# Layer-0 mixer reworked: pool projection split off into its own stream units and steps, normalisation folded into a diagonal matmul transpose, c broadcast by DMA, start-up loads spread over two queues

A Trainium2 kernel in Tile, reviewed for correctness before it was run.

## The reference

~~~python
import jax, jax.numpy as jnp
from jax import lax
import numpy as np
D_MODEL = 1024
BATCH = 1
SEQ = 256
DEPTH = 2
HEAD_DIM = 64
ATTN_WIDTH = D_MODEL // 2
ATTN_HEADS = ATTN_WIDTH // HEAD_DIM
POOL_WIDTH = D_MODEL - ATTN_WIDTH
POOL_WINDOWS = (2, 4, 8, 16)
POOL_GROUPS = len(POOL_WINDOWS)
POOL_GROUP_DIM = POOL_WIDTH // POOL_GROUPS
MIX_WIDTH = ATTN_WIDTH + POOL_WIDTH
IN_WIDTH = 3 * ATTN_WIDTH + POOL_WIDTH
MOBA_BLOCK = 256
MOBA_TOP_K = 3
Q_CHUNK = 32
ROPE_THETA = 500000.0
ROT_DIM = HEAD_DIM // 4
D_FF = ((8 * D_MODEL // 3 + 255) // 256) * 256
CONV_WIDTH = 3
NORM_EPS = 1e-6
NEG_INF = -1e30
kernel_name = "hybrid_moba_pool_convffn_adaln"
def rms_norm(x, gain):
    xf = x.astype(jnp.float32)
    y = xf * lax.rsqrt(jnp.mean(xf * xf, axis=-1, keepdims=True) + NORM_EPS)
    return (y * gain.astype(jnp.float32)).astype(x.dtype)
def partial_rotary(x, cos, sin):
    half = ROT_DIM // 2
    x1 = x[..., :half]
    x2 = x[..., half:ROT_DIM]
    return jnp.concatenate([x1 * cos - x2 * sin, x2 * cos + x1 * sin, x[..., ROT_DIM:]], axis=-1)
def moba_attention(q, k, v):
    b, h, s, d = q.shape
    nb = -(-s // MOBA_BLOCK)
    pad = nb * MOBA_BLOCK - s
    kb = jnp.pad(k, ((0, 0), (0, 0), (0, pad), (0, 0))).reshape(b, h, nb, MOBA_BLOCK, d)
    vb = jnp.pad(v, ((0, 0), (0, 0), (0, pad), (0, 0))).reshape(b, h, nb, MOBA_BLOCK, d)
    kmean = jnp.mean(kb.astype(jnp.float32), axis=3)
    pos = jnp.arange(s)
    qblk = pos // MOBA_BLOCK
    gate = jnp.einsum('bhsd,bhnd->bhsn', q.astype(jnp.float32), kmean)
    past = jnp.arange(nb)[None, :] < qblk[:, None]
    gate = jnp.where(past, gate, NEG_INF)
    k_sel = min(MOBA_TOP_K, nb)
    _, top_idx = lax.top_k(gate, k_sel)
    top_valid = top_idx < qblk[:, None]
    own = jnp.broadcast_to(qblk[None, None, :, None], (b, h, s, 1))
    sel = jnp.concatenate([top_idx.astype(jnp.int32), own.astype(jnp.int32)], axis=-1)
    slot_valid = jnp.concatenate([top_valid, jnp.ones((b, h, s, 1), dtype=bool)], axis=-1)
    nc = s // Q_CHUNK
    def to_chunks(a):
        return jnp.moveaxis(a.reshape(b, h, nc, Q_CHUNK, *a.shape[3:]), 2, 0)
    bi = jnp.arange(b)[:, None, None, None]
    hi = jnp.arange(h)[None, :, None, None]
    offs = jnp.arange(MOBA_BLOCK)
    scale = d ** -0.5
    def chunk_fn(args):
        qc, selc, validc, tc = args
        kg = kb[bi, hi, selc]
        vg = vb[bi, hi, selc]
        sc = jnp.einsum('bhcd,bhcnkd->bhcnk', qc, kg).astype(jnp.float32) * scale
        kpos = selc[..., None] * MOBA_BLOCK + offs
        mask = validc[..., None] & (kpos <= tc[None, None, :, None, None])
        sc = jnp.where(mask, sc, NEG_INF)
        p = jax.nn.softmax(sc.reshape(b, h, Q_CHUNK, -1), axis=-1).reshape(sc.shape)
        return jnp.einsum('bhcnk,bhcnkd->bhcd', p.astype(vg.dtype), vg)
    out = lax.map(chunk_fn, (to_chunks(q), to_chunks(sel), to_chunks(slot_valid),
                             pos.reshape(nc, Q_CHUNK)))
    return jnp.moveaxis(out, 0, 2).reshape(b, h, s, d)
def multiscale_pool(p, w_pool, pool_scale):
    b, s, _ = p.shape
    pf = p.astype(jnp.float32)
    cs = jnp.pad(jnp.cumsum(pf, axis=1), ((0, 0), (1, 0), (0, 0)))
    t = jnp.arange(s)
    outs = []
    for g, w in enumerate(POOL_WINDOWS):
        sl = slice(g * POOL_GROUP_DIM, (g + 1) * POOL_GROUP_DIM)
        cg = cs[:, :, sl]
        lower = jnp.pad(cg[:, :s + 1 - w], ((0, 0), (w - 1, 0), (0, 0)))
        count = jnp.minimum(t + 1, w).astype(jnp.float32)[None, :, None]
        outs.append((cg[:, 1:] - lower) / count - pf[:, :, sl])
    pooled = jnp.stack(outs, axis=2).astype(p.dtype)
    y = jnp.einsum('bsgc,gce->bsge', pooled, w_pool).reshape(b, s, POOL_WIDTH)
    return y * pool_scale
def conv_glu_ffn(h, w_up, conv_w, conv_b, w_down):
    u = h @ w_up
    s = u.shape[1]
    up = jnp.pad(u, ((0, 0), (CONV_WIDTH - 1, 0), (0, 0)))
    uc = conv_b + conv_w[0] * up[:, 0:s]
    for j in range(1, CONV_WIDTH):
        uc = uc + conv_w[j] * up[:, j:j + s]
    a, g = jnp.split(uc, 2, axis=-1)
    return (jax.nn.silu(a) * g) @ w_down
def setup_inputs(seed: int = 0) -> dict:
    key = jax.random.key(seed)
    ks = jax.random.split(key, 20)
    f32 = jnp.float32
    L, D = DEPTH, D_MODEL
    def nrm(k, shape, fan_in):
        return jax.random.normal(k, shape, f32) * (fan_in ** -0.5)
    def gain(k, shape):
        return 1.0 + 0.05 * jax.random.normal(k, shape, f32)
    return {
        "x": jax.random.normal(ks[0], (BATCH, SEQ, D), f32),
        "c": jax.random.normal(ks[1], (BATCH, D), f32),
        "w_ada": nrm(ks[2], (L, D, 6 * D), D),
        "b_ada": 0.02 * jax.random.normal(ks[3], (L, 6 * D), f32),
        "g_pre_mix": gain(ks[4], (L, D)),
        "w_in": nrm(ks[5], (L, D, IN_WIDTH), D),
        "w_pool": nrm(ks[6], (L, POOL_GROUPS, POOL_GROUP_DIM, POOL_GROUP_DIM), POOL_GROUP_DIM),
        "pool_scale": gain(ks[7], (L, POOL_WIDTH)),
        "attn_out_gain": gain(ks[8], (L, ATTN_WIDTH)),
        "pool_out_gain": gain(ks[9], (L, POOL_WIDTH)),
        "w_out": nrm(ks[10], (L, MIX_WIDTH, D), MIX_WIDTH),
        "g_post_mix": gain(ks[11], (L, D)),
        "g_pre_ffn": gain(ks[12], (L, D)),
        "w_up": nrm(ks[13], (L, D, 2 * D_FF), D),
        "conv_w": nrm(ks[14], (L, CONV_WIDTH, 2 * D_FF), CONV_WIDTH),
        "conv_b": 0.02 * jax.random.normal(ks[15], (L, 2 * D_FF), f32),
        "w_down": nrm(ks[16], (L, D_FF, D), D_FF),
        "g_post_ffn": gain(ks[17], (L, D)),
    }
def reference(x, c, w_ada, b_ada, g_pre_mix, w_in, w_pool, pool_scale, attn_out_gain,
              pool_out_gain, w_out, g_post_mix, g_pre_ffn, w_up, conv_w, conv_b, w_down,
              g_post_ffn):
    b, s, _ = x.shape
    pos = jnp.arange(s, dtype=jnp.float32)
    inv_freq = jnp.power(jnp.float32(ROPE_THETA),
                         -jnp.arange(0, ROT_DIM, 2, dtype=jnp.float32) / ROT_DIM)
    ang = pos[:, None] * inv_freq[None, :]
    cos = jnp.cos(ang).astype(x.dtype)
    sin = jnp.sin(ang).astype(x.dtype)
    c_act = jax.nn.silu(c)
    def heads(t):
        return t.reshape(b, s, ATTN_HEADS, HEAD_DIM).transpose(0, 2, 1, 3)
    for l in range(DEPTH):
        mod = c_act @ w_ada[l] + b_ada[l]
        sh1, sc1, gt1, sh2, sc2, gt2 = jnp.split(mod, 6, axis=-1)
        h = rms_norm(x, g_pre_mix[l]) * (1.0 + sc1[:, None]) + sh1[:, None]
        z = h @ w_in[l]
        q = z[..., 0:ATTN_WIDTH]
        k = z[..., ATTN_WIDTH:2 * ATTN_WIDTH]
        v = z[..., 2 * ATTN_WIDTH:3 * ATTN_WIDTH]
        pz = z[..., 3 * ATTN_WIDTH:]
        qh = partial_rotary(heads(q), cos, sin)
        kh = partial_rotary(heads(k), cos, sin)
        ao = moba_attention(qh, kh, heads(v)).transpose(0, 2, 1, 3).reshape(b, s, ATTN_WIDTH)
        po = multiscale_pool(pz, w_pool[l], pool_scale[l])
        merged = jnp.concatenate([rms_norm(ao, attn_out_gain[l]),
                                  rms_norm(po, pool_out_gain[l])], axis=-1)
        y = merged @ w_out[l]
        x = x + gt1[:, None] * rms_norm(y, g_post_mix[l])
        h = rms_norm(x, g_pre_ffn[l]) * (1.0 + sc2[:, None]) + sh2[:, None]
        y = conv_glu_ffn(h, w_up[l], conv_w[l], conv_b[l], w_down[l])
        x = x + gt2[:, None] * rms_norm(y, g_post_ffn[l])
    return x
_drawn_inputs = setup_inputs
def setup_inputs(seed=0):
    import zlib
    import numpy as np
    out = dict(_drawn_inputs(seed))
    spreads = {}
    factors = {'conv_b': 4.15}
    for name, (base, spread) in spreads.items():
        noise = np.random.default_rng([zlib.crc32(name.encode()), seed]).standard_normal(out[name].shape)
        drawn = base * np.exp(spread * noise) if base else spread * noise
        out[name] = __import__('jax').numpy.asarray(drawn.astype(out[name].dtype))
    for name, factor in factors.items():
        out[name] = (out[name] * factor).astype(out[name].dtype)
    return out
~~~

## The kernel before

This version passed the check below.

~~~python
from contextlib import ExitStack
import numpy as np
import concourse.bass as bass
import concourse.tile as tile
from concourse import mybir
from concourse._compat import with_exitstack
F32 = mybir.dt.float32
F32R = mybir.dt.float32r
AF = mybir.ActivationFunctionType
OP = mybir.AluOpType
PSUM = bass.MemoryType.PSUM
L, S, D, FF, H = 2, 256, 1024, 2816, 8
NK = D // 128
NJ = FF // 128
EPS = 1e-6
RAW_BUFS = 4
PART_BUFS = 8
LEAD = 6
ACT_BUFS = 13
DEFER = 6
LAG = 2
W4_BUFS = 7
ORDER = [
    "ah2 gp0 kq0 gp1 sc0 kq1 gp2 sc1 gp3 sc2 pc pt0 pt1 sr wi ah4 at0 ah6 tr0 at1 sc3 tr1 wp ah8 s20 pt2 "
    "at2 ah6 pt3 tr2 wo0 at3 as gt s21 wo1 tr3 s23 wo2 ps s22 wo3",
    "kq0 ph0 sc1 ph1 ah4 sc0 ph2 ph3 pt0 kq1 at0 s20 sr tr0 pt1 sc2 sc3 at1 tr1 wo0 pt3 pc wi pt2 s22 wp "
    "at2 tr2 wo1 at3 s21 as tr3 gt wo2 ps wo3 s23",
]
V_BADA, V_GPREM, V_GPREF, V_GPOSTM, V_GPOSTF = 0, 48, 56, 64, 72
T_ROPE, T_WIN, T_N = 384, 448, 448 + 4 * 272
V_AGAIN, V_PGAIN, V_PSC, V_CW, V_CB, V_N = 80, 84, 88, 92, 224, 268
class Stream:
    def __init__(self, nc, pool):
        self.nc, self.pool = nc, pool
        self.units, self.tiles, self.done, self.slots = [], [], [], []
        self.parts, self.queue, self.used = [], [], 0
        self.loaded = 0
    def load(self, dst, src):
        self.add(src, dst)
        self.done[-1] = True
    def add(self, src, n, cuts=()):
        i = len(self.units)
        self.units.append((src, n))
        self.done.append(False)
        for j, (a, b) in enumerate(cuts):
            self.cut(i, a, b, j == len(cuts) - 1)
        return i
    def cut(self, i, a, b, last):
        self.queue.append((i, a, b, last))
    def pump(self):
        while self.loaded < len(self.units):
            src, n = self.units[self.loaded]
            t = None
            if not isinstance(n, int):
                self.nc.sync.dma_start(n, src)
            elif len(self.slots) < RAW_BUFS or self.done[self.slots[-RAW_BUFS]]:
                t = self.pool.tile([128, 2048], F32, tag="raw", name="raw", bufs=RAW_BUFS)
                self.nc.sync.dma_start(t[:, :n], src)
                self.slots.append(self.loaded)
            else:
                return
            self.tiles.append(t)
            self.loaded += 1
    def raw(self, i):
        self.pump()
        return self.tiles[i]
    def free(self, i):
        self.done[i] = True
        self.pump()
    def ahead(self, n=LEAD):
        nc = self.nc
        while len(self.parts) < min(self.used + min(n, PART_BUFS), len(self.queue)):
            i, a, b, last = self.queue[len(self.parts)]
            self.pump()
            if i >= self.loaded:
                break
            src = self.raw(i)[:, a:b]
            hi = self.pool.tile([128, 1024], F32R, tag="hi", name="hi", bufs=PART_BUFS)
            lo = self.pool.tile([128, 1024], F32R, tag="lo", name="lo", bufs=PART_BUFS)
            nc.scalar.copy(hi[:, :b - a], src)
            nc.vector.tensor_sub(lo[:, :b - a], src, hi[:, :b - a].bitcast(F32))
            self.parts.append((hi, lo))
            if last:
                self.free(i)
    def part(self, k=0):
        self.ahead(k + 1)
        return self.parts[self.used + k]
    def use(self):
        self.used += 1
@with_exitstack
def trunk(ctx: ExitStack, tc: tile.TileContext, x, c, ct, vec, ident_d, tab_d, w_a1, w_gt, w_s2, w_g2,
          w_in0, w_qkv, w_pz, w_pool, w_out, w_up, w_down, out):
    nc = tc.nc
    cst = ctx.enter_context(tc.tile_pool(name="cst", bufs=1))
    wp = ctx.enter_context(tc.tile_pool(name="wp", bufs=1))
    wk = ctx.enter_context(tc.tile_pool(name="wk", bufs=1))
    pp = ctx.enter_context(tc.tile_pool(name="pp", bufs=1, space=PSUM))
    st = Stream(nc, wp)
    def mm3(o, lh, ll, rh, rl, start, stop):
        nc.tensor.matmul(o, lh, rh, start=start, stop=False, skip_group_check=True)
        nc.tensor.matmul(o, lh, rl, start=False, stop=False, skip_group_check=True)
        nc.tensor.matmul(o, ll, rh, start=False, stop=stop, skip_group_check=True)
    def bank(tag, name):
        return pp.tile([128, 512], F32, tag=tag, name=name, bufs=4)
    def w4(name):
        return wk.tile([128, 1024], F32, tag="w4", name=name, bufs=W4_BUFS)
    def w2(name):
        return wk.tile([128, 512], F32, tag="w2", name=name, bufs=3)
    def small(n, name, bufs=4):
        return wk.tile([128, n], F32, tag=name, name=name, bufs=bufs)
    def act_parts(name):
        return (wk.tile([128, S], F32R, tag="ah", name=name + "h", bufs=ACT_BUFS),
                wk.tile([128, S], F32R, tag="al", name=name + "l", bufs=ACT_BUFS))
    cbc = cst.tile([128, D], F32, name="cbc")
    ctt = cst.tile([128, NK], F32, name="ctt")
    vecs = cst.tile([128, L, V_N], F32, name="vecs")
    xt = [cst.tile([128, D], F32, name=f"x{b}") for b in range(2)]
    ident = cst.tile([128, 128], F32, name="ident")
    tab = cst.tile([128, T_N], F32, name="tab")
    mask = tab[:, 0:384]
    ones = cst.tile([128, 1], F32, name="ones")
    powc = cst.tile([128, 2], F32, name="powc")
    dummy = cst.tile([128, 1], F32, name="dummy")
    mod = [cst.tile([128, 48], F32, name=f"mod{l}") for l in range(L)]
    coef = [cst.tile([128, 32], F32, name=f"coef{l}") for l in range(L)]
    wpool = [cst.tile([128, 4, 128], F32, name=f"wpool{l}") for l in range(L)]
    A1, GT, A2, G2, WD = {}, {}, {}, {}, {}
    half2 = [(0, 1024), (1024, 2048)]
    def add_a1(l, j):
        A1[l, j] = st.add(w_a1[l, j], 2048)
    def by_half(src):
        return [(src[:, a:b], 1024) for a, b in half2]
    def add_gt(l, f, u):
        GT[l, f, u] = st.add(w_gt[l, f, u], 2048)
    def add_s2(l, j):
        A2[l, j] = st.add(w_s2[l, j], 2048)
    def add_g2(l, j):
        G2[l, j] = st.add(w_g2[l, j], 2048)
    def add_up(l, j):
        st.add(w_up[l, j], 2048, half2)
    def add_down(l, i):
        if i % 2 == 0:
            WD[l] = st.add(w_down[l, i // 2], 2048)
        st.cut(WD[l], (i % 2) * 1024, (i % 2 + 1) * 1024, i % 2 == 1)
    EXTRA = [{}, {}]
    for i, e in enumerate([(True, 1, i) for i in range(8)] + [(False, 0, i) for i in range(4)]):
        EXTRA[0].setdefault(2 + 3 * i // 2, []).append(e)
    for i in range(4):
        EXTRA[1].setdefault(3 + 3 * i, []).append((False, 1, i))
    for j in range(8):
        if j:
            add_a1(0, j)
        else:
            A1[0, 0] = [st.add(*h) for h in by_half(w_a1[0, 0])]
        if 0 < j < NK - 1:
            st.add(w_in0[j], 2048, half2)
        else:
            for h in by_half(w_in0[j]):
                st.add(*h, [(0, 1024)])
    st.load(ctt, ct)
    st.load(tab, tab_d)
    st.load(vecs[:, :, V_GPREF:], vec[:, :, V_GPREF:])
    for i in range(L):
        st.load(wpool[i], w_pool[i])
    for u in range(4):
        add_gt(0, 0, u)
        st.add(w_out[0, u], 2048, half2)
    for j in range(4):
        add_s2(0, j)
    for l in range(L):
        if l == 1:
            for k in range(1, NK):
                st.add(w_qkv[k], 1536, [(0, 1024), (1024, 1536)])
            for u in range(2):
                st.add(w_pz[u], 2048, half2)
            for u in range(4):
                st.add(w_out[1, u], 2048, half2)
            for u in range(4):
                add_s2(1, u)
        for j in range(2):
            add_up(l, j)
        for u in range(4):
            add_gt(l, 1, u)
        for j in range(2, NJ):
            add_up(l, j)
            if j - LAG < NJ - DEFER:
                add_down(l, j - LAG)
            for f, ll, i in EXTRA[l].get(j, []):
                (add_a1 if f else add_g2)(ll, i)
        for i in range(NJ - DEFER, NJ):
            add_down(l, i)
        if l == 0:
            st.add(w_qkv[0], 1536, [(0, 1024), (1024, 1536)])
            for u in range(4):
                add_gt(1, 0, u)
    def table(func):
        tc.keep_in_program_order(nc.scalar.activation(dummy, dummy, func))
    def dots(l, i, chs):
        t = st.raw(i)
        for n, ch in enumerate(chs):
            w = t[:, n * D:(n + 1) * D]
            nc.vector.tensor_tensor_reduce(
                w, w, cbc, 1.0, vecs[:, l, V_BADA + ch:V_BADA + ch + 1], op0=OP.mult, op1=OP.add,
                accum_out=mod[l][:, ch:ch + 1])
        st.free(i)
    def ada1(l, j):
        if l or j:
            dots(l, A1[l, j], (8 + j, j))
        else:
            for i, ch in zip(A1[0, 0], (8, 0)):
                dots(0, i, (ch,))
    def ada2(l, j):
        dots(l, A2[l, j], (32 + 2 * j, 33 + 2 * j))
        pre_coef(l, True, 2 * j, 2 * j + 2)
    def ada_g2(l, j):
        dots(l, G2[l, j], (40 + 2 * j, 41 + 2 * j))
    gps = {}
    def ada_gt(l, f, u, tag):
        if u == 0:
            gps[l, f] = bank(tag, "gacc")
        t = st.raw(GT[l, f, u])
        for q in range(4):
            kh, blk = q // 2, q % 2
            nc.tensor.matmul(gps[l, f][32 * q:32 * q + 32, :],
                             ctt[:, u + 4 * kh:u + 4 * kh + 1].to_broadcast([128, 32]),
                             t[:, kh * 1024 + blk * 512:kh * 1024 + blk * 512 + 512],
                             start=(u == 0), stop=(u == 3), skip_group_check=True,
                             tile_position=(0, 32 * q))
        st.free(GT[l, f, u])
        if u == 3:
            e = w2("grow")
            nc.scalar.copy(e, gps[l, f])
            gps[l, f] = e
    def group_cols(l, f, s0, tag):
        e = gps.pop((l, f))
        p = bank(tag, "gT")
        for j in range(4):
            nc.tensor.transpose(p[:, j * 128:(j + 1) * 128], e[:, j * 128:(j + 1) * 128], ident)
        m = mod[l][:, s0:s0 + 8].rearrange("p (b j) -> p b j", b=2)
        bias = vecs[:, l, V_BADA + s0:V_BADA + s0 + 8].rearrange("p (b j) -> p b j", b=2)
        pv = p.rearrange("p (j q r) -> p q j r", j=4, q=4)
        nc.vector.tensor_add(m, pv[:, 0:2, :, 0], bias)
        nc.vector.tensor_add(m, pv[:, 2:4, :, 0], m)
    def gate_tile(l, f, tag):
        s0 = 40 if f else 16
        if not f:
            group_cols(l, f, s0, tag)
        o0 = 24 if f else 16
        g0 = V_GPOSTF if f else V_GPOSTM
        nc.vector.tensor_mul(coef[l][:, o0:o0 + 8], mod[l][:, s0:s0 + 8], vecs[:, l, g0:g0 + 8])
        g = wk.tile([128, D], F32, tag="gate", name="gate", bufs=1)
        for hf in range(2):
            p = bank(tag, "gps")
            for j in range(4):
                k = o0 + hf * 4 + j
                nc.tensor.transpose(p[:, j * 128:(j + 1) * 128],
                                    coef[l][:, k:k + 1].to_broadcast([128, 128]), ident)
            nc.scalar.copy(g[:, hf * 512:(hf + 1) * 512], p)
        return g
    def pre_coef(l, f, j0, j1):
        g0 = V_GPREF if f else V_GPREM
        s0 = 32 if f else 8
        o0 = 8 if f else 0
        nc.vector.scalar_tensor_tensor(coef[l][:, o0 + j0:o0 + j1], mod[l][:, s0 + j0:s0 + j1], 1.0,
                                       vecs[:, l, g0 + j0:g0 + j1], op0=OP.add, op1=OP.mult)
    def mean_sq(src, acc, scale=1.0 / 32.0):
        t = wk.tile([128, 512], F32, tag="sqs", name="sqs", bufs=1)
        nc.scalar.activation(t[:, :src.shape[1]], src, AF.Square, scale=scale, accum_out=acc)
    def rstd(ms, name):
        t = small(2, name)
        nc.gpsimd.tensor_scalar(t[:, 0:1], ms[:, 0:1], EPS, None, op0=OP.add)
        nc.gpsimd.tensor_tensor(t[:, 0:1], t[:, 0:1], ms[:, 1:2], op=OP.add)
        nc.gpsimd.tensor_tensor(t[:, 1:2], t[:, 0:1], powc[:, 0:1], op=OP.pow)
        return t[:, 1:2]
    halves = [slice(0, 512), slice(512, 1024)]
    def pre_stats(b):
        ms = small(2, "msx")
        for hf in range(2):
            mean_sq(xt[b][:, halves[hf]], ms[:, hf:hf + 1])
        return rstd(ms, "rx")
    def pre_scale(b, r):
        xn = w4(f"xn{b}")
        for hf in range(2):
            tc.keep_in_program_order(
                nc.vector.tensor_scalar(xn[:, halves[hf]], xt[b][:, halves[hf]], r, None, op0=OP.mult))
        return xn
    def tail(mms, ys, g, ra, after):
        ms = [small(2, "msy") for b in range(2)]
        yg = [w4("yg") for b in range(2)]
        sc = 1.0 / 32.0
        xn, rx = [], [None, None]
        for b in range(2):
            for hf in range(2):
                mms(b, hf)
                y, o, gh = ys[b][hf], yg[b][:, halves[hf]], g[:, halves[hf]]
                mean_sq(y, ms[b][:, hf:hf + 1], ra[b][1] if ra else sc)
                if ra:
                    nc.vector.scalar_tensor_tensor(o, y, ra[b][0], gh, op0=OP.mult, op1=OP.mult)
                else:
                    nc.vector.tensor_mul(o, y, gh)
                if b and not hf and after is None:
                    xn.append(pre_scale(0, rx[0]))
            r = rstd(ms[b], "ry")
            for hf in range(2):
                nc.vector.scalar_tensor_tensor(xt[b][:, halves[hf]], yg[b][:, halves[hf]], r,
                                               xt[b][:, halves[hf]], op0=OP.mult, op1=OP.add)
            if after is None:
                rx[b] = pre_stats(b)
                if b:
                    xn.append(pre_scale(1, rx[1]))
            else:
                after(b)
            if not b:
                st.ahead()
        return xn
    class Normed:
        def __init__(self, l, f):
            self.l, self.f, self.h, self.T = l, f, [], []
        def trans(self, j, b, xn):
            if j % 2 == 0 and len(self.T) <= j // 2:
                self.T.append(bank("acc" if self.f and j > 3 else "ps", "T"))
            o = (j % 2) * 256 + b * 128
            nc.tensor.transpose(self.T[j // 2][:, o:o + 128], xn[:, j * 128:(j + 1) * 128], ident)
        def src(self, j):
            return self.T[j // 2][:, (j % 2) * 256:(j % 2) * 256 + 256]
        def make(self, j, src, on_act, b=None, between=None):
            l, f = self.l, self.f
            sl = slice(0, S) if b is None else slice(b * 128, (b + 1) * 128)
            a = coef[l][:, (8 if f else 0) + j:(8 if f else 0) + j + 1]
            s = mod[l][:, (24 if f else 0) + j:(24 if f else 0) + j + 1]
            h = wk.tile([128, S], F32, tag="h32", name="h32", bufs=2)[:, sl]
            if not b:
                self.h.append(act_parts("h"))
            th, tl, src = self.h[j][0][:, sl], self.h[j][1][:, sl], src[:, sl]
            o = nc.scalar.activation(th, src, AF.Identity, scale=a, bias=s)
            if between:
                tc.keep_in_program_order(o)
                between()
            if on_act:
                o = nc.scalar.activation(h, src, AF.Identity, scale=a, bias=s)
                if between:
                    tc.keep_in_program_order(o)
            else:
                nc.vector.tensor_scalar(h, src, a, s, op0=OP.mult, op1=OP.add)
            nc.vector.tensor_sub(tl, h, th.bitcast(F32))
    def mixer(l, xn, gap):
        nh = Normed(l, False)
        pz = None
        qk = [[bank("acc", f"qk{b}{i}") for i in range(2)] for b in range(2)]
        vps = None
        def w_in(o, k, b, w, c0, n=1):
            sl = slice(b * 128, (b + 1) * 128)
            hh, hl = nh.h[k]
            for i in range(n):
                cs = slice(c0 + i * 512, c0 + (i + 1) * 512)
                mm3(o[i], hh[:, sl], hl[:, sl], w[0][:, cs], w[1][:, cs],
                    start=(k == 0), stop=(k == NK - 1))
        if l == 0:
            xT = [w4(f"xT{i}") for i in range(2)]
            for j in range(NK):
                for b in range(2):
                    nh.trans(j, b, xn[b])
                if j % 2:
                    nc.scalar.copy(xT[j // 4][:, (j % 4 - 1) * 256:(j % 4 + 1) * 256], nh.T[j // 2])
            vps = [bank("ps", f"v{b}") for b in range(2)]
            pz = [bank("ps", f"pz{i}") for i in range(2)]
            def chunk(k):
                ada1(0, k)
                pre_coef(0, False, k, k + 1)
                n = 4 if k else 2
                st.ahead(n - 1)
                nh.make(k, xT[k // 4][:, (k % 4) * 256:(k % 4 + 1) * 256], True, between=lambda: st.ahead(n))
            chunk(0)
            for k in range(NK):
                if k < NK - 1:
                    chunk(k + 1)
                wqk, wvp = st.part(0), st.part(1)
                for b in range(2):
                    w_in(qk[b], k, b, wqk, 0, 2)
                    w_in([vps[b], pz[b]], k, b, wvp, 0, 2)
                st.use()
                st.use()
        else:
            def w_in_block(k, b):
                wqk, wv = st.part(0), st.part(1)
                w_in(qk[b], k, b, wqk, 0, 2)
                w_in([vps[b]], k, b, wv, 0)
            vps = [bank("ps", f"v{b}") for b in range(2)]
            for b in range(2):
                for j in range(4):
                    nh.trans(j, b, xn[b])
                nh.make(0, nh.src(0), False, b)
                if b == 0:
                    w_in_block(0, 0)
            gap()
            for j in range(1, 4):
                nh.make(j, nh.src(j), False)
            for k in range(NK):
                for b in range(0 if k else 1, 2):
                    w_in_block(k, b)
                st.use()
                st.use()
                st.ahead()
                if k in (1, 3):
                    for j in (k + 3, k + 4):
                        for b in range(2):
                            nh.trans(j, b, xn[b])
                        nh.make(j, nh.src(j), False)
        if l == 0:
            nc.scalar.activation(ctt, ctt, AF.Silu)
        table(AF.Exp)
        qs = []
        def rope(b):
            t = w4(f"qk{b}")
            nc.scalar.copy(t[:, 0:512], qk[b][0])
            nc.vector.tensor_copy(t[:, 512:1024], qk[b][1])
            hd = t.rearrange("p (h d) -> p h d", d=64)
            sw = w2("rope")[:, 0:256].rearrange("p (h d) -> p h d", d=16)
            tb = [tab[:, T_ROPE + b * 32 + i:T_ROPE + b * 32 + i + n][:, None, :].to_broadcast([128, 16, n])
                  for i, n in ((0, 16), (16, 8), (24, 8))]
            nc.vector.tensor_mul(sw[:, :, 0:8], hd[:, :, 8:16], tb[1])
            nc.vector.tensor_mul(sw[:, :, 8:16], hd[:, :, 0:8], tb[2])
            nc.vector.tensor_mul(hd[:, :, 0:16], hd[:, :, 0:16], tb[0])
            nc.vector.tensor_add(hd[:, :, 0:16], hd[:, :, 0:16], sw)
            qs.append(t)
        qt, kt = w4("q"), w4("k")
        def qk_trans(i, c2):
            p = bank("acc", "qT")
            for ch in range(2):
                for b in range(2):
                    c0 = i * 512 + (2 * c2 + ch) * 128
                    nc.tensor.transpose(p[:, ch * 256 + b * 128:ch * 256 + (b + 1) * 128],
                                        qs[b][:, c0:c0 + 128], ident)
            (nc.vector.tensor_copy if i else nc.scalar.copy)(
                (kt if i else qt)[:, c2 * 512:(c2 + 1) * 512], p)
        rope(0)
        rope(1)
        vt = w4("v")
        for b in range(2):
            nc.scalar.copy(vt[:, b * 512:(b + 1) * 512], vps[b])
        rows = ((0, slice(0, 128)), (1, slice(128, 384)))
        sm, stt, pts, scp, outs, merged = {}, {}, {}, {}, {}, {}
        ssq = small(8, "ssq", 1).rearrange("p (b c) -> p b c", b=2)
        def scores(ch):
            tag = "acc" if ch < 2 else "ps"
            scp[ch] = [bank(tag, "sc") for hd in range(2)]
            for hd in range(2):
                pr = slice(hd * 64, hd * 64 + 64)
                q_, k_ = qt[pr, ch * 256:ch * 256 + 256], kt[pr, ch * 256:ch * 256 + 256]
                nc.tensor.matmul(scp[ch][hd][:, 0:128], q_[:, 0:128], k_[:, 0:128], start=True, stop=True)
                nc.tensor.matmul(scp[ch][hd][:, 128:384], q_[:, 128:256], k_, start=True, stop=True)
        def soft_a(ch):
            sm[ch] = wk.tile([128, 2, 384], F32, tag="sm", name="sm", bufs=2)
            s_ = stt[ch] = small(16, "st")
            for hd in range(2):
                for b, sl in rows:
                    i = hd * 2 + b
                    nc.vector.tensor_tensor_reduce(sm[ch][:, hd, sl], scp[ch][hd][:, sl], mask[:, sl],
                                                   1.0, -3.0e38, op0=OP.add, op1=OP.max,
                                                   accum_out=s_[:, i:i + 1])
                nc.vector.tensor_scalar(s_[:, 4 + 2 * hd:6 + 2 * hd], s_[:, 2 * hd:2 * hd + 2], -0.125,
                                        None, op0=OP.mult)
                for b, sl in rows:
                    i = hd * 2 + b
                    nc.scalar.activation(sm[ch][:, hd, sl], sm[ch][:, hd, sl], AF.Exp, scale=0.125,
                                         bias=s_[:, 4 + i:5 + i], accum_out=s_[:, 8 + i:9 + i])
        def p_trans(ch):
            tag = "acc" if ch < 2 else "ps"
            pts[ch] = wk.tile([128, 2, 384], F32, tag="pts", name="pts", bufs=2)
            for hd in range(2):
                p = bank(tag, "pT")
                for i in range(3):
                    nc.tensor.transpose(p[:, i * 128:(i + 1) * 128], sm[ch][:, hd, i * 128:(i + 1) * 128],
                                        ident)
                nc.scalar.copy(pts[ch][:, hd, :], p[:, 0:384])
        def attend(ch):
            ao = bank("ps", "ao")
            for b in range(2):
                for hd in range(2):
                    o = ao[:, b * 128 + hd * 64:b * 128 + hd * 64 + 64]
                    for i in range(b + 1):
                        c0 = i * 512 + (2 * ch + hd) * 64
                        nc.tensor.matmul(o, pts[ch][:, hd, (b + i) * 128:(b + i + 1) * 128],
                                         vt[:, c0:c0 + 64], start=(i == 0), stop=(i == b),
                                         skip_group_check=True)
            s_ = stt[ch]
            nc.vector.reciprocal(s_[:, 12:16], s_[:, 8:12])
            an = outs[ch] = wk.tile([128, 256], F32, tag="an", name="an", bufs=2)
            nc.vector.tensor_mul(
                an.rearrange("p (b h d) -> p b h d", b=2, h=2),
                ao[:, 0:256].rearrange("p (b h d) -> p b h d", b=2, h=2),
                s_[:, 12:16].rearrange("p (h b) -> p b h", b=2)[:, :, :, None].to_broadcast([128, 2, 2, 64]))
            for b in range(2):
                mean_sq(an[:, b * 128:(b + 1) * 128], ssq[:, b, ch:ch + 1], 1.0 / 16.0)
        def attn_trans(ch):
            p = bank("ps", "aT")
            for b in range(2):
                nc.tensor.transpose(p[:, b * 128:(b + 1) * 128], outs[ch][:, b * 128:(b + 1) * 128], ident)
            merge(ch, p[:, 0:256], vecs[:, l, V_AGAIN + ch:V_AGAIN + ch + 1])
        def merge(k, p, gain):
            th, tl = act_parts("mg")
            nc.scalar.activation(th, p, AF.Copy, scale=gain)
            nc.vector.scalar_tensor_tensor(tl, p, gain, th.bitcast(F32), op0=OP.mult, op1=OP.subtract)
            merged[k] = (th, tl)
        pool = {}
        def p_half(q):
            nonlocal pz
            if q == 0:
                pz = [bank("ps", f"pz{b}") for b in range(2)]
            for b in range(2):
                for kk in range(2):
                    w_in([pz[b]], q * 2 + kk, b, st.part(), kk * 512)
            st.use()
            st.ahead()
        def p_copy():
            pool["z"] = w4("pz")
            nc.vector.tensor_copy(pool["z"][:, 0:512], pz[0])
            nc.scalar.copy(pool["z"][:, 512:1024], pz[1])
        def windows():
            z = pool["z"]
            pool["d"] = w4("pd")
            for i in range(2):
                p = bank("ps", "pw")
                for g in (2 * i, 2 * i + 1):
                    o = p[:, (g % 2) * 256:(g % 2) * 256 + 256]
                    zc = [z[:, b * 512 + g * 128:b * 512 + (g + 1) * 128] for b in range(2)]
                    t = T_WIN + g * 272
                    nc.tensor.matmul(o[:, 0:128], zc[0], tab[:, t:t + 128], start=True, stop=True)
                    nc.tensor.matmul(o[:, 128:256], zc[1], tab[:, t + 128:t + 256], start=True,
                                     stop=False, skip_group_check=True)
                    nc.tensor.matmul(o[:, 128:144], zc[0], tab[:, t + 256:t + 272], start=False,
                                     stop=True, skip_group_check=True)
                nc.scalar.copy(pool["d"][:, i * 512:(i + 1) * 512], p)
        def scale_row():
            p = bank("ps", "psr")
            for g in range(4):
                nc.tensor.transpose(p[:, g * 128:(g + 1) * 128],
                                    vecs[:, l, V_PSC + g:V_PSC + g + 1].to_broadcast([128, 128]), ident)
            pool["row"] = wk.tile([128, 512], F32, tag="psr", name="psr", bufs=1)
            nc.scalar.copy(pool["row"], p)
        def w_pools():
            ms = small(2, "msp", 1)
            for b in range(2):
                p = bank("ps", "po")
                for g in range(4):
                    d = pool["d"][:, g * 256 + b * 128:g * 256 + (b + 1) * 128]
                    nc.tensor.matmul(p[:, g * 128:(g + 1) * 128], d, wpool[l][:, g, :], start=True, stop=True)
                y = pool["z"][:, b * 512:(b + 1) * 512]
                nc.vector.tensor_mul(y, p, pool["row"])
                mean_sq(y, ms[:, b:b + 1], 1.0 / 16.0)
            t = pool["rp"] = small(4, "rp", 1)
            nc.gpsimd.tensor_scalar(t[:, 0:2], ms, 0.5, EPS, op0=OP.mult, op1=OP.add)
            nc.gpsimd.tensor_tensor(t[:, 0:2], t[:, 0:2], powc[:, 0:1].to_broadcast([128, 2]), op=OP.pow)
        def attn_sums():
            t = small(10, "ra", 1)
            nc.vector.tensor_reduce(t[:, 0:2], ssq, axis=mybir.AxisListType.X, op=OP.add)
            nc.vector.tensor_scalar(t[:, 0:2], t[:, 0:2], 0.5, EPS, op0=OP.mult, op1=OP.add)
            nc.gpsimd.tensor_tensor(t[:, 4:6], t[:, 0:2], powc[:, 1:2].to_broadcast([128, 2]), op=OP.pow)
            nc.gpsimd.tensor_tensor(t[:, 8:10], pool["rp"][:, 0:2], t[:, 4:6], op=OP.mult)
            nc.gpsimd.tensor_tensor(t[:, 2:4], t[:, 0:2], powc[:, 0:1].to_broadcast([128, 2]), op=OP.pow)
            nc.gpsimd.tensor_scalar(t[:, 6:8], t[:, 2:4], 1.0 / 32.0, None, op0=OP.mult)
            pool["ra"] = t
        def pool_scale():
            dg = wk.tile([128, S], F32, tag="h32", name="dg", bufs=2)
            for b in range(2):
                nc.vector.tensor_scalar(dg[:, b * 128:(b + 1) * 128], ident, pool["ra"][:, 8 + b:9 + b],
                                        None, op0=OP.mult)
            for g in range(4):
                p = bank("ps", "pT")
                for b in range(2):
                    c0 = b * 512 + g * 128
                    nc.tensor.matmul(p[:, b * 128:(b + 1) * 128], pool["z"][:, c0:c0 + 128],
                                     dg[:, b * 128:(b + 1) * 128], start=True, stop=True)
                merge(4 + g, p[:, 0:256], vecs[:, l, V_PGAIN + g:V_PGAIN + g + 1])
        ys = []
        def w_out_mm(k, b, n, last, hfs=(0, 1)):
            mh, ml = merged[k]
            wh, wl = st.part(n)
            sl = slice(b * 128, (b + 1) * 128)
            for hf in hfs:
                mm3(ys[b][hf], mh[:, sl], ml[:, sl], wh[:, halves[hf]], wl[:, halves[hf]],
                    start=(k == 0), stop=last)
        def w_out_attn(ch):
            if ch == 0:
                ys.extend([bank("acc", f"y{b}{hf}") for hf in range(2)] for b in range(2))
            for b in range(2):
                w_out_mm(ch, b, 0, False)
            st.use()
            st.ahead()
        def ada_rounds(us):
            for u in us:
                ada_gt(l, 0, u, "ps")
        gate = None
        def step(name):
            nonlocal gate
            f, i = name[:2], int(name[2:] or 0)
            if f == "gp":
                ada_rounds((i,))
            elif f == "kq":
                qk_trans(0, i)
                qk_trans(1, i)
            elif f == "sr":
                scale_row()
            elif f == "pc":
                p_copy()
            elif f == "sc":
                scores(i)
                soft_a(i)
            elif f == "wi":
                windows()
            elif f == "wp":
                w_pools()
            elif f == "pt":
                p_trans(i)
            elif f == "at":
                attend(i)
            elif f == "tr":
                attn_trans(i)
            elif f == "wo":
                w_out_attn(i)
            elif f == "ah":
                st.ahead(i)
            elif f == "s2":
                ada2(l, i)
            elif f == "as":
                table(AF.Silu)
                attn_sums()
            elif f == "ps":
                pool_scale()
            elif f == "gt":
                gate = gate_tile(l, False, "ps")
            elif f == "ph":
                p_half(i)
            else:
                raise ValueError(name)
        for name in ORDER[l].split():
            step(name)
        def mms(b, hf):
            for k in range(4, 8):
                w_out_mm(k, b, 0 if b and hf else k - 4, k == 7, (hf,))
                if b and hf:
                    st.use()
        st.ahead(PART_BUFS)
        t = pool["ra"]
        return tail(mms, ys, gate, [(t[:, 2 + b:3 + b], t[:, 6 + b:7 + b]) for b in range(2)], None)
    def ffn(l, xn):
        nh = Normed(l, True)
        acc, s = None, {}
        def up_half(u, k0):
            wh, wl = st.part()
            for k in range(k0, k0 + 4):
                for low in (False, True):
                    up_k(u, wh, wl, k, low)
            st.use()
            st.ahead()
        def up_k(u, wh, wl, k, low):
            for i in range(2):
                cs = slice((k % 4) * 256 + i * 128, (k % 4) * 256 + (i + 1) * 128)
                o, r = u[:, i * 256:(i + 1) * 256], nh.h[k][low]
                for w in (wh,) if low else (wh, wl):
                    nc.tensor.matmul(o, w[:, cs], r, start=(k == 0 and i == 0 and w is wh and not low),
                                     stop=(k == NK - 1 and low), skip_group_check=True)
        def conv_glu(j, u):
            t = w2("cv").rearrange("p (a s) -> p a s", a=2)
            for i in range(2):
                ch = j + i * NJ
                cw = [vecs[:, l, V_CW + n * 44 + ch:V_CW + n * 44 + ch + 1] for n in range(3)]
                cb = vecs[:, l, V_CB + ch:V_CB + ch + 1]
                p = u[:, i * 256:(i + 1) * 256]
                nc.scalar.activation(t[:, i], p, AF.Identity, scale=cw[2], bias=cb)
                nc.vector.scalar_tensor_tensor(t[:, i, 1:], p[:, :S - 1], cw[1], t[:, i, 1:],
                                               op0=OP.mult, op1=OP.add)
                nc.vector.scalar_tensor_tensor(t[:, i, 2:], p[:, :S - 2], cw[0], t[:, i, 2:],
                                               op0=OP.mult, op1=OP.add)
                if i == 0:
                    nc.scalar.activation(t[:, 0], t[:, 0], AF.Silu)
            nc.vector.tensor_mul(t[:, 0], t[:, 0], t[:, 1])
            sh, sl = act_parts("s")
            nc.scalar.copy(sh, t[:, 0])
            nc.vector.tensor_sub(sl, t[:, 0], sh.bitcast(F32))
            s[j] = (sh, sl)
        def down(j, b, n=0, hfs=(0, 1)):
            nonlocal acc
            if acc is None:
                acc = [[bank("acc", f"d{bb}{hf}") for hf in range(2)] for bb in range(2)]
            sl = slice(b * 128, (b + 1) * 128)
            wh, wl = st.part(n)
            for hf in hfs:
                mm3(acc[b][hf], s[j][0][:, sl], s[j][1][:, sl], wh[:, halves[hf]], wl[:, halves[hf]],
                    start=(j == 0), stop=(j == NJ - 1))
        for u in range(4):
            ada_gt(l, 1, u, "acc")
        for j in range(NK):
            nh.trans(j, 0, xn[0])
        group_cols(l, 1, 24, "acc")
        for j in range(NK):
            nh.trans(j, 1, xn[1])
        us = [bank("ps", "u") for j in range(2)]
        ws = [[st.part(2 * j + q) for q in range(2)] for j in range(2)]
        for k in range(NK):
            nh.make(k, nh.src(k), True)
            if k == 4:
                st.ahead(5)
        for k in range(NK):
            for low in (False, True):
                for j in range(2):
                    up_k(us[j], *ws[j][k // 4], k, low)
        for i in range(4):
            st.use()
        st.ahead()
        for j in range(2):
            conv_glu(j, us[j])
        gate = None
        for j in range(2, NJ):
            u = bank("ps", "u")
            up_half(u, 0)
            up_half(u, 4)
            conv_glu(j, u)
            i = j - LAG
            if i < NJ - DEFER:
                for b in range(2):
                    down(i, b)
                st.use()
                st.ahead()
            for f, ll, i in EXTRA[l].get(j, []):
                (ada1 if f else ada_g2)(ll, i)
            if l == 0 and j == 18:
                pre_coef(1, False, 0, 8)
            if j == 20:
                gate = gate_tile(l, True, "ps")
        for i in range(NJ - LAG, NJ - DEFER):
            for b in range(2):
                down(i, b)
            st.use()
            st.ahead()
        st.ahead(PART_BUFS)
        def mms(b, hf):
            for i in range(NJ - DEFER, NJ):
                down(i, b, 0 if b and hf else i - (NJ - DEFER), (hf,))
                if b and hf:
                    st.use()
        def store(b):
            for hf in halves:
                nc.sync.dma_start(out[b * 128:(b + 1) * 128, hf], xt[b][:, hf])
        return tail(mms, acc, gate, None, store if l + 1 == L else None)
    row = w4("row")[0:1, 0:D]
    nc.sync.dma_start(row, c)
    for b in range(2):
        nc.sync.dma_start(xt[b], x[b * 128:(b + 1) * 128, :])
    nc.sync.dma_start(ident, ident_d)
    nc.sync.dma_start(vecs[:, :, 0:V_GPREF], vec[:, :, 0:V_GPREF])
    nc.gpsimd.memset(ones, 1.0)
    nc.gpsimd.memset(powc[:, 0:1], -0.5)
    nc.gpsimd.memset(powc[:, 1:2], 0.5)
    nc.gpsimd.memset(dummy, 0.0)
    st.pump()
    for hf in range(2):
        p = bank("ps", "cb")
        nc.tensor.matmul(p, ones[0:1, 0:1].to_broadcast([1, 128]), row[:, halves[hf]], start=True, stop=True)
        nc.scalar.activation(cbc[:, halves[hf]], p, AF.Silu)
    xn = []
    for b in range(2):
        t = small(2, "r0")
        xn.append(w4(f"xn{b}"))
        nc.vector.tensor_tensor_reduce(xn[b], xt[b], xt[b], 1.0 / D, EPS, op0=OP.mult, op1=OP.add,
                                       accum_out=t[:, 0:1])
        nc.gpsimd.tensor_tensor(t[:, 1:2], t[:, 0:1], powc[:, 0:1], op=OP.pow)
        nc.vector.tensor_scalar(xn[b], xt[b], t[:, 1:2], None, op0=OP.mult)
    xn = mixer(0, xn, None)
    xn = ffn(0, xn)
    def gap():
        for u in range(4):
            ada_gt(1, 0, u, "ps")
    xn = mixer(1, xn, gap)
    ffn(1, xn)
def _tables():
    pos = np.arange(S, dtype=np.float32)
    inv = np.power(np.float32(500000.0), -np.arange(0, 16, 2, dtype=np.float32) / np.float32(16))
    ang = pos[:, None] * inv[None, :].astype(np.float32)
    cos, sin = np.cos(ang).T.astype(np.float32), np.sin(ang).T.astype(np.float32)
    t = np.zeros((128, T_N), np.float32)
    i, j = np.arange(128)[:, None], np.arange(128)[None, :]
    causal = np.where(j <= i, 0.0, -1e30).astype(np.float32)
    t[:, 0:128] = causal
    t[:, 256:384] = causal
    for b in range(2):
        c, s_ = cos[:, b * 128:(b + 1) * 128].T, sin[:, b * 128:(b + 1) * 128].T
        t[:, T_ROPE + b * 32:T_ROPE + (b + 1) * 32] = np.concatenate([c, c, -s_, s_], axis=1)
    for g in range(4):
        w = 2 << g
        o = T_WIN + g * 272
        band, eye = (i <= j) & (i > j - w), (i == j).astype(np.float32)
        t[:, o:o + 128] = band / np.minimum(j + 1, w).astype(np.float32) - eye
        t[:, o + 128:o + 256] = band / np.float32(w) - eye
        t[:, o + 256:o + 272] = (i > j[:, :16] + 128 - w) / np.float32(w)
    return t
def kernel(**inputs):
    import concourse.bacc as _bacc
    from concourse.bass_utils import run_bass_kernel_spmd as _run
    a = {k: np.asarray(v) for k, v in inputs.items()}
    C = np.ascontiguousarray
    def feat(v):
        return v.reshape(L, -1, 128).transpose(2, 0, 1)
    vec = np.concatenate([feat(a[n]) for n in (
        "b_ada", "g_pre_mix", "g_pre_ffn", "g_post_mix", "g_post_ffn", "attn_out_gain",
        "pool_out_gain", "pool_scale", "conv_w", "conv_b")], axis=2)
    wT = a["w_ada"].transpose(0, 2, 1).reshape(L, 6, 8, 128, D)
    w_a1 = np.stack([wT[:, 1], wT[:, 0]], axis=3).reshape(L, 8, 128, 2 * D)
    def pairs(i):
        return wT[:, i].reshape(L, 4, 2, 128, D).transpose(0, 1, 3, 2, 4).reshape(L, 4, 128, 2 * D)
    w_gt = a["w_ada"].reshape(L, 2, 4, 128, 6, D).transpose(0, 4, 2, 3, 1, 5)
    w_gt = w_gt.reshape(L, 6, 4, 128, 2 * D)
    w_in, w_in1 = a["w_in"], a["w_in"][1]
    w_pz = w_in1[:, 1536:].reshape(2, 4, 128, 512).transpose(0, 2, 1, 3)
    w_out = a["w_out"].reshape(L, 4, 2, 128, D).transpose(0, 1, 3, 2, 4).reshape(L, 4, 128, 2 * D)
    w_up = a["w_up"].reshape(L, NK, 128, 2, NJ, 128).transpose(0, 4, 2, 1, 3, 5)
    w_down = a["w_down"].reshape(L, NJ // 2, 2, 128, D).transpose(0, 1, 3, 2, 4)
    arrays = {
        "x_d": a["x"].reshape(S, D), "c_d": a["c"].reshape(1, D), "ct_d": a["c"].reshape(NK, 128).T,
        "vec_d": vec, "ident_d": np.eye(128, dtype=np.float32), "tab_d": _tables(),
        "w_a1_d": w_a1, "w_gt_d": w_gt[:, [2, 3]], "w_s2_d": pairs(4), "w_g2_d": pairs(5),
        "w_in0_d": w_in[0].reshape(NK, 128, 2048), "w_qkv_d": w_in1[:, :1536].reshape(NK, 128, 1536),
        "w_pz_d": w_pz.reshape(2, 128, 2048), "w_pool_d": a["w_pool"].transpose(0, 2, 1, 3),
        "w_out_d": w_out, "w_up_d": w_up.reshape(L, NJ, 128, 2048),
        "w_down_d": w_down.reshape(L, NJ // 2, 128, 2 * D),
    }
    arrays = {k: C(v) for k, v in arrays.items()}
    nc = _bacc.Bacc("TRN2", target_bir_lowering=False, num_devices=1)
    args = [nc.dram_tensor(k, v.shape, mybir.dt.from_np(v.dtype), kind="ExternalInput").ap()
            for k, v in arrays.items()]
    o = nc.dram_tensor("out_0_dram", (1, S, D), F32, kind="ExternalOutput").ap()
    with tile.TileContext(nc) as tc:
        trunk(tc, *args, o.rearrange("b s d -> (b s) d"))
    r = _run(nc, [arrays], core_ids=[0])
    return r.results[0]["out_0_dram"]
~~~

## The change

Layer 0 now projects q, k and v first, as layer 1 does, and streams the pool columns of `w_in` afterwards through `p_half`, so the critical weights arrive sooner. The scaled copy of x, its transposes and the `xT` evacuation are replaced by fp32 matmuls of x against diag(rstd), and `make` reads the result straight from PSUM. The broadcast of c comes from one DMA instead of a matmul. Start-up loads move to the ACT queue so that the sync queue starts on weights at once.

~~~diff
--- before.py
+++ after.py
@@ -20,10 +20,10 @@
 DEFER = 6
 LAG = 2
 W4_BUFS = 7
 ORDER = [
-    "ah2 gp0 kq0 gp1 sc0 kq1 gp2 sc1 gp3 sc2 pc pt0 pt1 sr wi ah4 at0 ah6 tr0 at1 sc3 tr1 wp ah8 s20 pt2 "
-    "at2 ah6 pt3 tr2 wo0 at3 as gt s21 wo1 tr3 s23 wo2 ps s22 wo3",
+    "kq0 ph0 sc1 ph1 ah4 sc0 ph2 ph3 pt0 kq1 at0 gp0 sr tr0 pt1 gp1 sc2 sc3 gp2 at1 tr1 gp3 wo0 pt3 pc wi "
+    "pt2 s20 wp at2 tr2 wo1 at3 s21 as tr3 gt wo2 s22 ps wo3 s23",
     "kq0 ph0 sc1 ph1 ah4 sc0 ph2 ph3 pt0 kq1 at0 s20 sr tr0 pt1 sc2 sc3 at1 tr1 wo0 pt3 pc wi pt2 s22 wp "
     "at2 tr2 wo1 at3 s21 as tr3 gt wo2 ps wo3 s23",
 ]
 V_BADA, V_GPREM, V_GPREF, V_GPOSTM, V_GPOSTF = 0, 48, 56, 64, 72
@@ -88,9 +88,9 @@
     def use(self):
         self.used += 1
 @with_exitstack
 def trunk(ctx: ExitStack, tc: tile.TileContext, x, c, ct, vec, ident_d, tab_d, w_a1, w_gt, w_s2, w_g2,
-          w_in0, w_qkv, w_pz, w_pool, w_out, w_up, w_down, out):
+          w_qkv, w_pz, w_pool, w_out, w_up, w_down, out):
     nc = tc.nc
     cst = ctx.enter_context(tc.tile_pool(name="cst", bufs=1))
     wp = ctx.enter_context(tc.tile_pool(name="wp", bufs=1))
     wk = ctx.enter_context(tc.tile_pool(name="wk", bufs=1))
@@ -117,9 +117,8 @@
     xt = [cst.tile([128, D], F32, name=f"x{b}") for b in range(2)]
     ident = cst.tile([128, 128], F32, name="ident")
     tab = cst.tile([128, T_N], F32, name="tab")
     mask = tab[:, 0:384]
-    ones = cst.tile([128, 1], F32, name="ones")
     powc = cst.tile([128, 2], F32, name="powc")
     dummy = cst.tile([128, 1], F32, name="dummy")
     mod = [cst.tile([128, 48], F32, name=f"mod{l}") for l in range(L)]
     coef = [cst.tile([128, 32], F32, name=f"coef{l}") for l in range(L)]
@@ -149,31 +148,32 @@
         EXTRA[1].setdefault(3 + 3 * i, []).append((False, 1, i))
     for j in range(8):
         if j:
             add_a1(0, j)
+            st.add(w_qkv[0, j], 1536, [(0, 1024), (1024, 1536)])
         else:
             A1[0, 0] = [st.add(*h) for h in by_half(w_a1[0, 0])]
-        if 0 < j < NK - 1:
-            st.add(w_in0[j], 2048, half2)
-        else:
-            for h in by_half(w_in0[j]):
-                st.add(*h, [(0, 1024)])
+            st.add(w_qkv[0, 0][:, 0:1024], 1024, [(0, 1024)])
+            st.add(w_qkv[0, 0][:, 1024:1536], 512, [(0, 512)])
     st.load(ctt, ct)
     st.load(tab, tab_d)
     st.load(vecs[:, :, V_GPREF:], vec[:, :, V_GPREF:])
     for i in range(L):
         st.load(wpool[i], w_pool[i])
+    for u in range(2):
+        st.add(w_pz[0, u], 2048, half2)
     for u in range(4):
         add_gt(0, 0, u)
+    for u in range(4):
         st.add(w_out[0, u], 2048, half2)
     for j in range(4):
         add_s2(0, j)
     for l in range(L):
         if l == 1:
             for k in range(1, NK):
-                st.add(w_qkv[k], 1536, [(0, 1024), (1024, 1536)])
+                st.add(w_qkv[1, k], 1536, [(0, 1024), (1024, 1536)])
             for u in range(2):
-                st.add(w_pz[u], 2048, half2)
+                st.add(w_pz[1, u], 2048, half2)
             for u in range(4):
                 st.add(w_out[1, u], 2048, half2)
             for u in range(4):
                 add_s2(1, u)
@@ -189,9 +189,9 @@
                 (add_a1 if f else add_g2)(ll, i)
         for i in range(NJ - DEFER, NJ):
             add_down(l, i)
         if l == 0:
-            st.add(w_qkv[0], 1536, [(0, 1024), (1024, 1536)])
+            st.add(w_qkv[1, 0], 1536, [(0, 1024), (1024, 1536)])
             for u in range(4):
                 add_gt(1, 0, u)
     def table(func):
         tc.keep_in_program_order(nc.scalar.activation(dummy, dummy, func))
@@ -320,8 +320,14 @@
             if j % 2 == 0 and len(self.T) <= j // 2:
                 self.T.append(bank("acc" if self.f and j > 3 else "ps", "T"))
             o = (j % 2) * 256 + b * 128
             nc.tensor.transpose(self.T[j // 2][:, o:o + 128], xn[:, j * 128:(j + 1) * 128], ident)
+        def scaled(self, j, b, x, dg):
+            if j % 2 == 0 and len(self.T) <= j // 2:
+                self.T.append(bank("ps", "T"))
+            o = (j % 2) * 256 + b * 128
+            nc.tensor.matmul(self.T[j // 2][:, o:o + 128], x[:, j * 128:(j + 1) * 128], dg, start=True,
+                             stop=True)
         def src(self, j):
             return self.T[j // 2][:, (j % 2) * 256:(j % 2) * 256 + 256]
         def make(self, j, src, on_act, b=None, between=None):
             l, f = self.l, self.f
@@ -354,39 +360,37 @@
             for i in range(n):
                 cs = slice(c0 + i * 512, c0 + (i + 1) * 512)
                 mm3(o[i], hh[:, sl], hl[:, sl], w[0][:, cs], w[1][:, cs],
                     start=(k == 0), stop=(k == NK - 1))
+        def w_in_block(k, b):
+            wqk, wv = st.part(0), st.part(1)
+            w_in(qk[b], k, b, wqk, 0, 2)
+            w_in([vps[b]], k, b, wv, 0)
+        vps = [bank("ps", f"v{b}") for b in range(2)]
         if l == 0:
-            xT = [w4(f"xT{i}") for i in range(2)]
-            for j in range(NK):
+            def trans(j):
                 for b in range(2):
-                    nh.trans(j, b, xn[b])
-                if j % 2:
-                    nc.scalar.copy(xT[j // 4][:, (j % 4 - 1) * 256:(j % 4 + 1) * 256], nh.T[j // 2])
-            vps = [bank("ps", f"v{b}") for b in range(2)]
-            pz = [bank("ps", f"pz{i}") for i in range(2)]
+                    nh.scaled(j, b, xt[b], xn[b])
             def chunk(k):
                 ada1(0, k)
                 pre_coef(0, False, k, k + 1)
                 n = 4 if k else 2
                 st.ahead(n - 1)
-                nh.make(k, xT[k // 4][:, (k % 4) * 256:(k % 4 + 1) * 256], True, between=lambda: st.ahead(n))
+                nh.make(k, nh.src(k), True, between=lambda: st.ahead(n))
+            for j in range(4):
+                trans(j)
             chunk(0)
             for k in range(NK):
                 if k < NK - 1:
                     chunk(k + 1)
-                wqk, wvp = st.part(0), st.part(1)
                 for b in range(2):
-                    w_in(qk[b], k, b, wqk, 0, 2)
-                    w_in([vps[b], pz[b]], k, b, wvp, 0, 2)
+                    w_in_block(k, b)
                 st.use()
                 st.use()
+                if k in (0, 2):
+                    trans(k + 4)
+                    trans(k + 5)
         else:
-            def w_in_block(k, b):
-                wqk, wv = st.part(0), st.part(1)
-                w_in(qk[b], k, b, wqk, 0, 2)
-                w_in([vps[b]], k, b, wv, 0)
-            vps = [bank("ps", f"v{b}") for b in range(2)]
             for b in range(2):
                 for j in range(4):
                     nh.trans(j, b, xn[b])
                 nh.make(0, nh.src(0), False, b)
@@ -742,31 +746,27 @@
         def store(b):
             for hf in halves:
                 nc.sync.dma_start(out[b * 128:(b + 1) * 128, hf], xt[b][:, hf])
         return tail(mms, acc, gate, None, store if l + 1 == L else None)
-    row = w4("row")[0:1, 0:D]
-    nc.sync.dma_start(row, c)
+    nc.sync.dma_start(cbc, c.to_broadcast([128, D]))
     for b in range(2):
-        nc.sync.dma_start(xt[b], x[b * 128:(b + 1) * 128, :])
-    nc.sync.dma_start(ident, ident_d)
-    nc.sync.dma_start(vecs[:, :, 0:V_GPREF], vec[:, :, 0:V_GPREF])
-    nc.gpsimd.memset(ones, 1.0)
+        nc.scalar.dma_start(xt[b], x[b * 128:(b + 1) * 128, :])
+    nc.scalar.dma_start(ident, ident_d)
+    nc.scalar.dma_start(vecs[:, :, 0:V_GPREF], vec[:, :, 0:V_GPREF])
     nc.gpsimd.memset(powc[:, 0:1], -0.5)
     nc.gpsimd.memset(powc[:, 1:2], 0.5)
     nc.gpsimd.memset(dummy, 0.0)
     st.pump()
-    for hf in range(2):
-        p = bank("ps", "cb")
-        nc.tensor.matmul(p, ones[0:1, 0:1].to_broadcast([1, 128]), row[:, halves[hf]], start=True, stop=True)
-        nc.scalar.activation(cbc[:, halves[hf]], p, AF.Silu)
+    nc.scalar.activation(cbc, cbc, AF.Silu)
     xn = []
     for b in range(2):
         t = small(2, "r0")
-        xn.append(w4(f"xn{b}"))
-        nc.vector.tensor_tensor_reduce(xn[b], xt[b], xt[b], 1.0 / D, EPS, op0=OP.mult, op1=OP.add,
-                                       accum_out=t[:, 0:1])
+        tc.keep_in_program_order(
+            nc.scalar.activation(w4("sq"), xt[b], AF.Square, scale=1.0 / 32.0, accum_out=t[:, 0:1]))
+        nc.gpsimd.tensor_scalar(t[:, 0:1], t[:, 0:1], EPS, None, op0=OP.add)
         nc.gpsimd.tensor_tensor(t[:, 1:2], t[:, 0:1], powc[:, 0:1], op=OP.pow)
-        nc.vector.tensor_scalar(xn[b], xt[b], t[:, 1:2], None, op0=OP.mult)
+        xn.append(small(128, f"dg{b}", 1))
+        nc.vector.tensor_scalar(xn[b], ident, t[:, 1:2], None, op0=OP.mult)
     xn = mixer(0, xn, None)
     xn = ffn(0, xn)
     def gap():
         for u in range(4):
@@ -809,19 +809,19 @@
     def pairs(i):
         return wT[:, i].reshape(L, 4, 2, 128, D).transpose(0, 1, 3, 2, 4).reshape(L, 4, 128, 2 * D)
     w_gt = a["w_ada"].reshape(L, 2, 4, 128, 6, D).transpose(0, 4, 2, 3, 1, 5)
     w_gt = w_gt.reshape(L, 6, 4, 128, 2 * D)
-    w_in, w_in1 = a["w_in"], a["w_in"][1]
-    w_pz = w_in1[:, 1536:].reshape(2, 4, 128, 512).transpose(0, 2, 1, 3)
+    w_in = a["w_in"]
+    w_pz = w_in[:, :, 1536:].reshape(L, 2, 4, 128, 512).transpose(0, 1, 3, 2, 4)
     w_out = a["w_out"].reshape(L, 4, 2, 128, D).transpose(0, 1, 3, 2, 4).reshape(L, 4, 128, 2 * D)
     w_up = a["w_up"].reshape(L, NK, 128, 2, NJ, 128).transpose(0, 4, 2, 1, 3, 5)
     w_down = a["w_down"].reshape(L, NJ // 2, 2, 128, D).transpose(0, 1, 3, 2, 4)
     arrays = {
         "x_d": a["x"].reshape(S, D), "c_d": a["c"].reshape(1, D), "ct_d": a["c"].reshape(NK, 128).T,
         "vec_d": vec, "ident_d": np.eye(128, dtype=np.float32), "tab_d": _tables(),
         "w_a1_d": w_a1, "w_gt_d": w_gt[:, [2, 3]], "w_s2_d": pairs(4), "w_g2_d": pairs(5),
-        "w_in0_d": w_in[0].reshape(NK, 128, 2048), "w_qkv_d": w_in1[:, :1536].reshape(NK, 128, 1536),
-        "w_pz_d": w_pz.reshape(2, 128, 2048), "w_pool_d": a["w_pool"].transpose(0, 2, 1, 3),
+        "w_qkv_d": w_in[:, :, :1536].reshape(L, NK, 128, 1536), "w_pz_d": w_pz.reshape(L, 2, 128, 2048),
+        "w_pool_d": a["w_pool"].transpose(0, 2, 1, 3),
         "w_out_d": w_out, "w_up_d": w_up.reshape(L, NJ, 128, 2048),
         "w_down_d": w_down.reshape(L, NJ // 2, 128, 2 * D),
     }
     arrays = {k: C(v) for k, v in arrays.items()}
~~~

## The check

The check is the build for the chip, then a run in the instruction-level simulator with its race detector on. The run must end, and the outputs must be finite and agree with the reference within bounds. The ways it can end:

A. it passes
B. a data race: two accesses to the same memory (SBUF, PSUM or DRAM) that nothing orders, a PSUM bank conflict among them
C. a semaphore race: a wait that different increments can meet, or an increment or clear that is not ordered with a wait and can change what the wait sees
D. deadlock or hang: instructions wait on each other for ever, whether the build finds the cycle, the simulator stops, or the run times out
E. NaN or inf turns up in an output or on the way
F. wrong values: finite, but they differ from the reference by more than the check allows
G. a read of memory that was never written or still holds another tile's data, or an access out of bounds
H. the build refuses the kernel: no space, an operand or instruction that the hardware rules do not allow, or a check of the builder such as low-precision accumulation
I. the chip stops the program with an error

## The review, before the run

**Weight stream.** `raw(i)` indexes `self.tiles[i]`, so a unit that is not yet loaded fails the build. Number the raw units:
- R0-R3: the first `w_a1` halves and the two qkv pieces.
- R4-R17: `w_a1`/qkv pairs.
- R18-19: pz. R20-23: gt. R24-27: w_out. R28-31: s2. R32-33: up.

Each raw load needs the unit four back to be done.
- `chunk(6)` frees R14 and R15, which loads both pz units. `chunk(7)` loads R20 and R21.
- After `ph0`, `st.ahead()` converts P17-P19 and loads R22 and R23. P20 (w_out) is not loaded, so `ahead` breaks harmlessly.
- `gp0`-`gp3` free R20-R23 and load R24-R27. `wo0` comes after `gp3`, so `st.part(0)` finds P20.
- The `ahead` in `wo0` reaches P26 and loads R28-R30, which `s20`, `s21` and `s22` need. `wo1` converts P27 and loads R31 for `s23`.
- Parts are used as 16 (qkv), 4 (pz), 4 (`wo`), 4 (`mms`). That is 28, so the FFN starts at P28.
- Live parts never exceed `PART_BUFS`.

**PSUM tag "ps", four slots.** In the loop, T0, T1, v0 and v1 fill all four. T2 is first written after k=0, when `make(0)` and `make(1)` have read T0. T3 is first written after k=2, when `make(2)` and `make(3)` have read T1.

The tight stretch is `gp0` to `gp3`. There pz0, pz1 and gacc hold three slots, so ao0/psr/aT0, both banks of `sc2`, both of `sc3`, ao1 and aT1 share the fourth. The second bank of `sc2` must wait for `soft_a(2)` on hd=0. Those two DVE reductions need only the first bank's matmuls, plus an `sm` slot that `pt0` or `pt1` has already released. No release depends on a later first write, so this is slow but has no cycle. `gp3` then copies gacc out before `pt3`, and `pc` releases pz.

**Tag "acc".** qk takes four banks. The `kq`, `sc0`/`sc1` and `pt0`/`pt1` pairs all end before `wo0` takes four for `ys`.

**Accumulation bits.** The four matmuls of `scaled` in one bank each have start and stop set. The Trainium skill's PSUM page says a starting matmul clears bits, not data, so the earlier columns survive. gacc, v and pz each have their own bank for their whole accumulation.

**Mathematics.** `matmul(T, x[:, chunk], dg)` gives x[t,f]·r[t] at [f,t], the layout the old transpose produced. Square with scale 1/32 sums to the mean over 1024; EPS and pow follow. All four quarters of each T bank are written before `make` reads them. `pool_scale` already uses the same diagonal product.

**Layouts.** `w_pz` keeps k=4u+kk, which matches `q * 2 + kk`. The 512-wide v part is read only at columns 0:512. The `arrays` order matches the new `trunk` signature. No use of `ones`, `row` or `w_in0` remains.

**Step order.** `kq` precedes `sc`, `pt` precedes `at`, then `tr`, then `wo`. `pc` precedes `wi`, `sr` precedes `wp`, `wp` precedes `as`, `as` precedes `ps`, and `gp3` precedes `gt`. `nh.h` now lives through `ph3`; eight of 13 `ah` slots are held then, and merging starts later.

**DMA.** `c.to_broadcast([128, D])` repeats only a source. The in-place Silu on `cbc` and all reads are tracked by tile. The two `vecs` loads write disjoint columns.

**SBUF, the least trusted place.** `dg0` and `dg1` add 1024 bytes per partition; dropping `ones` returns 32. Padding to 32 bytes, the totals are cst 25,920, wp 98,304 and wk 88,096, or 212,320 in all. The Trainium skill's SBUF page leaves about 208 KiB usable, 212,992 bytes. Some 670 bytes remain, enough for a few small builder constants. The w4 tag peaks at seven (qk0, qk1, q, k, v, pz, pd) and the first two are free by then.

Chances: A 88%, B 1%, C 1%, D 3%, E 0.5%, F 2%, G 1%, H 3%, I 0.5%.

Forecast: A.

## The result

The version passed the check. It also gave the right result on a Trainium2 chip.

## Which parts matter

Each of these was run through the same check:

- the change without its part at lines 173 to 324 (from `st.add(w_qkv[k], 1536, [(0, 1024), (1024, 1536)])`) of the kernel before: was refused by the build ("IndexError: index 2 for dimension 0 is out of range [0, 2) for [2, 8, 128, 1536]. Note bass does not support negative indexing. /   line 827, in kernel: trunk(tc, *args, o.rearrange("b s d -> (b s) d")) /   line 173, in trunk: st.add(w_qkv[k], 1536, [(0, 1024), (1024, 1536)])")

## Why

The reordered kernel holds because its stream units, PSUM banks and tile layouts still arrive in the order in which the code asks for them. The result settles the outcome; most of the reasons below come from reading code.

**Weight arrays.** `w_qkv` and `w_pz` gained a leading layer dimension, so every layer-1 use needs an extra index, as in `st.add(w_qkv[1, k], 1536, [(0, 1024), (1024, 1536)])`. The one partial run decides this point. With lines 173 to 324 left as before, the build stopped with "index 2 for dimension 0 is out of range [0, 2) for [2, 8, 128, 1536]". The loop starts at `k` = 1, so `w_qkv[1]` passed the index check and only the next trip was refused. Anything in that part that runs later was never reached.

**Unit order.** `pump` loads a raw unit only when the raw unit four places back is done. The w_out units therefore depend on the four gt units being freed by `gp0` to `gp3`. All four stand before `wo0` in `ORDER[0]`, and each s2 step follows the `wo` step whose `ahead` makes its load possible. Had `wo0` stood before `gp0`, `ahead` would have broken off and `self.parts[self.used + k]` would have had no entry (not run).

**PSUM during projection.** Tag "ps" has four slots, and T0, T1, v0 and v1 fill them. `if k in (0, 2):` places the first write of T2 after `make(0)` and `make(1)`, and that of T3 after `make(2)` and `make(3)`. Those calls read T0 and T1.

Moving the pool columns to `p_half` is what makes room. Suppose pz had stayed in this loop. In code order v0, v1, pz0 and pz1 would be first written at `k` = 0, T2 later in the loop, and the copies that free v and pz after the loop. T2 would wait for a bank whose last matmul needs `make(4)`, which reads T2: a cycle (not run).

**PSUM during attention.** From `gp0` to `gp3`, pz0, pz1 and gacc hold three slots. In code order `scores(2)` first writes its bank for `hd` = 0 and then its bank for `hd` = 1. The reductions of `soft_a(2)` that free the first bank come after both. The second bank waits for those reductions, and of the shared slots they need the first bank, an `st` slot not used before and an `sm` slot already released by `pt0` or `pt1`. There is no cycle, only lost overlap.

**Transposing by a diagonal matmul.** `scaled` writes four 128-column results into one bank, each with `start=True` and `stop=True`. The Trainium skill's PSUM page says such a start clears the written-bits of the bank and leaves its data. Nothing accumulates onto these columns, so the earlier quarters survive. The product with `dg` gives x times rstd in the layout that the old transpose gave.

**Pool columns.** Part `q` of `w_pz` holds contraction chunks 2q and 2q+1, which matches `q * 2 + kk`.

**What is not settled.** No run isolates the bank order, the step order, the diagonal matmul, the second start-up queue or the SBUF margin. That everything fits is shown; the exact remainder is not.

## On a chip

This version also gave the right result on a Trainium2 chip, so the basic question left by a simulator pass is answered here. What stays open is whether every run orders the two start-up queues and the shared banks equally well; nothing shown reports how many runs were made.

## The review in hindsight

The forecast was right. Two steps decided it: numbering the raw units R0 to R33 against the rule of four buffers, and counting the "ps" slots in the loop and between `gp0` and `gp3`. The remark that the reductions "need only the first bank's matmuls" closed the most plausible deadlock.

Two weak spots are real. The layout paragraph checked `w_pz` and the new signature but did not say that every layer-1 use of `w_qkv` had gained its index, although that is the very place where the partial run was refused. Comparing each `w_qkv[` with the array's new shape would have covered it.

The sentence "The w4 tag peaks at seven (qk0, qk1, q, k, v, pz, pd) and the first two are free by then" contradicts itself. `sc3` precedes `pc`, so in code order q and k have had their last reader before pz is first written as well. Counted in code order, the mixer's peak there is five: qk0, qk1, q, k and v. The error was on the safe side.

The byte total agrees with a recount from the tile shapes. The pass confirms the fit, not the stated remainder.

## What to carry to other kernels

When an array gains a leading dimension, check every index into it against the new shape: a stale index can pass while it stays below the new first size, as `w_qkv[1]` did before `w_qkv[2]` was refused. When steps of a shared stream are reordered, number the units and find, for each one used, which earlier step frees the buffer that it loads into. When several independent matmuls share a PSUM bank, check before each separate start that no accumulation in that bank and quadrant is still open, because the start clears that group's written-bits.
